# Two-layer conditioned transformer with attention, spatial gating, Fourier mixing and feed-forward

A Trainium2 kernel in Tile, and a series of changes to it. Each change is traced through the code, then its result is given.

The `Builder` methods record every operation in a `Plan` instead of issuing it. `Plan.place()` walks the recorded ops in program order, gives each tile, except those of `const` and `dram`, a slot of its class (34 for `A`, 3 for `raw`, 8 for `bank` and so on), and collects for each op the earlier ops it depends on, including the accesses of the tile that last had the slot. `Plan.order()` is a list scheduler: it models the five engines with `cost` and `LATENCY` and returns one sequence. `emit()` issues the ops in that sequence, with one tag of `bufs=1` for each slot. The matrix products of `mm3_step` and `down_steps` run as three float32r products of high and low parts into PSUM banks, which the scalar and vector engines read out into SBUF.

## The inputs

The reference program's inputs, by name, type and shape:

~~~text
x: float32 [1, 256, 1024]
c: float32 [1, 1024]
ctx: float32 [1, 256, 1024]
c_ctx: float32 [1024]
w_ada: float32 [2, 1024, 6144]
b_ada: float32 [2, 6144]
w_in: float32 [2, 1024, 6144]
q_gain: float32 [2, 128]
k_gain: float32 [2, 128]
sgu_ln_g: float32 [2, 512]
sgu_ln_b: float32 [2, 512]
w_spatial: float32 [2, 8, 128, 128]
b_spatial: float32 [2, 8, 128]
w_br_attn: float32 [2, 1024, 1024]
w_br_sgu: float32 [2, 512, 1024]
w_br_fourier: float32 [2, 512, 1024]
w_out: float32 [2, 1024, 1024]
ln1_g: float32 [2, 1024]
ln1_b: float32 [2, 1024]
w_up: float32 [2, 1024, 5632]
w_down: float32 [2, 2816, 1024]
ln2_g: float32 [2, 1024]
ln2_b: float32 [2, 1024]
~~~

## The kernel

This version passes the check below. Parts that the changes do not touch are left out, as marked.

~~~python
import heapq
from contextlib import ExitStack
import numpy as np
import concourse.bass as bass
import concourse.tile as tile
from concourse import mybir
from concourse.masks import make_identity
F32 = mybir.dt.float32
F32R = mybir.dt.float32r
BF16 = mybir.dt.bfloat16
AF = mybir.ActivationFunctionType
ALU = mybir.AluOpType
AX = mybir.AxisListType
PSUM = bass.MemoryType.PSUM
DRAM = bass.MemoryType.DRAM
D = 1024
KD = 8
DEPTH = 2
SEQ = 256
HD = 128
NQ = 8
NKV = 2
SGW = 512
FH = 2816
KF = FH // 128
ALPHA = float((2 * DEPTH) ** 0.25)
EPS = 1e-6
SCALE = float(HD ** -0.5)
GELU_C = float(np.sqrt(2.0 / np.pi))
GELU_A = 0.044715
AHEAD = 4
CLASSES = {"A": 34, "raw": 3, "whi": 3, "wlo": 3, "s": 10, "st": 64, "bank": 8, "const": 0, "dram": 0}
class View:
    def __init__(self, tile, idx, steps):
        self.tile, self.idx, self.steps = tile, idx, steps
    @property
    def shape(self):
        return [128] + list(self.idx.shape[1:])
    def _then(self, idx, *step):
        return View(self.tile, idx, self.steps + (step,))
    def __getitem__(self, key):
        return self._then(self.idx[key], "__getitem__", key)
    def bitcast(self, dt):
        return self._then(self.idx, "bitcast", dt)
    def unsqueeze(self, axis):
        return self._then(np.expand_dims(self.idx, axis), "unsqueeze", axis)
    def to_broadcast(self, shape):
        return self._then(np.broadcast_to(self.idx, [1] + list(shape[1:])), "to_broadcast", shape)
    def split(self, d):
        return self._then(self.idx.reshape(1, -1, d), "rearrange", "p (h d) -> p h d", d)
    def flat(self):
        return self._then(self.idx.reshape(1, -1), "rearrange", "p h d -> p (h d)", None)
    def columns(self):
        return self._then(self.idx.reshape(1, -1, 128)[:, :, 0], "rearrange", "o (j p) -> p (o j)", None, 128)
    def real(self):
        a = self.tile.ap
        for what, arg, *more in self.steps:
            if what == "rearrange":
                sizes = dict(zip("dp", more))
                a = a.rearrange(arg, **{k: n for k, n in sizes.items() if n})
            else:
                a = getattr(a, what)(arg)
        return a
    def span(self):
        return int(self.idx.min()), int(self.idx.max())
class TileRef(View):
    def __init__(self, cls, shape, dt, name):
        super().__init__(self, np.arange(int(np.prod(shape[1:]))).reshape([1] + list(shape[1:])), ())
        self.cls, self.full, self.dt, self.name = cls, list(shape), dt, name
        self.ap = None
        self.before, self.reads, self.writes = [], [], []
        self.first = self.last = None
class Engine:
    def __init__(self, plan, name):
        self._plan, self._name = plan, name
    def __getattr__(self, method):
        return lambda *a, **k: self._plan.add(self._name, method, a, k)
class Plan:
    ENGINES = ("tensor", "vector", "scalar", "gpsimd", "sync")
    LATENCY = {"tensor": 0.2, "vector": 0.15, "scalar": 0.14, "gpsimd": 0.1, "sync": 2.0}
    def __init__(self, classes):
        self.classes = classes
        self.ops = []
        for e in self.ENGINES:
            setattr(self, e, Engine(self, e))
    def tile(self, cls, shape, dt, name):
        return TileRef(cls, shape, dt, name)
    def add(self, eng, method, args, kw):
        outs = [kw["out"] if "out" in kw else args[0]]
        if kw.get("accum_out") is not None:
            outs.append(kw["accum_out"])
        every = [a for a in (*args, *kw.values()) if isinstance(a, View)]
        ins = [a for a in every if not any(a is o for o in outs)]
        outs = [o for o in outs if isinstance(o, View)]
        self.ops.append((eng, method, args, kw, outs, ins, self.cost(eng, method, args, kw, outs, ins)))
    def cost(self, eng, method, args, kw, outs, ins):
        src = ins[0] if ins else outs[0]
        n = max(v.idx.size for v in (outs[0:1] or ins[0:1]))
        if eng == "tensor":
            if method == "transpose":
                return 0.107
            if kw["rhs"].tile.dt == F32R:
                return max(n, 256) / 2400 + 0.002
            return max(4 * n / 2400, 0.214)
        if eng == "scalar":
            c = src.idx.size / 1200 + (0.05 if src.tile.cls == "bank" else 0.093)
            c += 0.18 if isinstance(kw.get("scale"), View) else 0
            return c + (0.093 if kw.get("accum_out") is not None else 0)
        if eng == "vector":
            n = max(v.idx.size for v in (*outs[:1], *ins))
            wide = [v for v in ins if v.idx.size > 8]
            fast = (method in ("tensor_scalar", "tensor_copy") and len(wide) == 1
                    and wide[0].tile.cls != "bank")
            return n / (1920 if fast else 960) + 0.07
        if eng == "gpsimd":
            return n / 440 + 0.1 if n > 64 else 0.4 + 0.19 * max(0, n - 1)
        return max(0.45, 128 * n * 4 / 360e3)
    def place(self):
        for i, (_, _, _, _, outs, ins, _) in enumerate(self.ops):
            for v in (*outs, *ins):
                t = v.tile
                if t.first is None:
                    t.first = i
                t.last = i
        free = {c: list(range(n)) for c, n in self.classes.items() if n}
        held = {}
        self.deps = []
        for i, (_, _, _, _, outs, ins, _) in enumerate(self.ops):
            deps = set()
            tiles = {id(v.tile): v.tile for v in (*outs, *ins)}.values()
            for t in tiles:
                if t.first == i and t.cls in free:
                    if not free[t.cls]:
                        raise RuntimeError(f"no {t.cls} slot for {t.name}: {sorted(o.name for k, o in held.items() if k[0] == t.cls)}")
                    t.slot = free[t.cls].pop(0)
                    old = held.get((t.cls, t.slot, "old"))
                    if old is not None:
                        t.before = [j for j, _, _ in old.reads + old.writes]
                    held[t.cls, t.slot] = t
            for v in ins:
                a, b = v.span()
                deps.update(j for j, x, y in v.tile.writes if x <= b and a <= y)
            for v in outs:
                a, b = v.span()
                t = v.tile
                deps.update(t.before)
                deps.update(j for j, x, y in t.writes + t.reads if x <= b and a <= y)
                t.reads = [r for r in t.reads if not (a <= r[1] and r[2] <= b)]
                t.writes = [r for r in t.writes if not (a <= r[1] and r[2] <= b)]
            for v in outs:
                v.tile.writes.append((i, *v.span()))
            for v in ins:
                if v.tile.cls != "const" or v.tile.name != "idn":
                    v.tile.reads.append((i, *v.span()))
            deps.discard(i)
            self.deps.append(deps)
            for t in tiles:
                if t.last == i and t.cls in free:
                    free[t.cls].append(t.slot)
                    held[t.cls, t.slot, "old"] = held.pop((t.cls, t.slot))
    def order(self):
        n = len(self.ops)
        users = [[] for _ in range(n)]
        waits = [len(d) for d in self.deps]
        for i, d in enumerate(self.deps):
            for j in d:
                users[j].append(i)
        ready = [0.0] * n
        self.start = [0.0] * n
        avail = {e: [] for e in self.ENGINES}
        future = {e: [] for e in self.ENGINES}
        clock = {e: 0.0 for e in self.ENGINES}
        for i in range(n):
            if not waits[i]:
                heapq.heappush(future[self.ops[i][0]], (0.0, i))
        out = []
        while len(out) < n:
            best = None
            for e in self.ENGINES:
                t = clock[e]
                if not avail[e]:
                    if not future[e]:
                        continue
                    t = max(t, future[e][0][0])
                if best is None or t < best[0]:
                    best = (t, e)
            t, e = best
            while future[e] and future[e][0][0] <= t:
                heapq.heappush(avail[e], heapq.heappop(future[e])[1])
            i = heapq.heappop(avail[e])
            c = self.ops[i][6]
            clock[e] = t + c
            self.start[i] = t
            out.append(i)
            for u in users[i]:
                lat = 0.0 if self.ops[u][0] == e == "tensor" else self.LATENCY[e]
                if self.ops[u][0] == "tensor" and e != "tensor":
                    lat += 0.12
                ready[u] = max(ready[u], t + c + lat)
                waits[u] -= 1
                if not waits[u]:
                    heapq.heappush(future[self.ops[u][0]], (ready[u], u))
        self.span = max(clock.values())
        return out
    def emit(self, nc, pools):
        self.place()
        for i in self.order():
            eng, method, args, kw, outs, ins, _ = self.ops[i]
            for v in (*outs, *ins):
                t = v.tile
                if t.ap is None:
                    tag = f"{t.cls}{t.slot}" if t.cls in self.classes and self.classes[t.cls] else t.name
                    t.ap = pools[t.cls].tile(t.full, t.dt, name=t.name, tag=tag)
            real = lambda a: a.real() if isinstance(a, View) else a
            getattr(getattr(nc, eng), method)(*map(real, args), **{k: real(a) for k, a in kw.items()})
class HL:
    def __init__(self, hi, lo):
        self.hi, self.lo = hi, lo
    def cols(self, a, b):
        return HL(self.hi[:, a:b], self.lo[:, a:b])
class Builder:
    def __init__(self, plan, io):
        self.nc, self.io = plan, io
        self.half = None
        self.ada_queue = []
        self.gate_rows = {}
        self.bg = []
        self.rate = 0.0
        self.credit = 0.0
    def a_tile(self, shape, dt, name):
        return self.nc.tile("A", shape, dt, name)
    def s_tile(self, shape, name, dt=F32):
        return self.nc.tile("s", shape, dt, name)
    def st(self, shape, name):
        return self.nc.tile("st", shape, F32, name)
    def bank(self, tag, shape, name):
        return self.nc.tile("bank", shape, F32, name)
    def const(self, shape, name):
        return self.nc.tile("const", shape, F32, name)
    def feats(self, n, N, name):
        out, tiles = [], []
        if N == 512:
            for i in range(n):
                t = self.a_tile([128, 2, 512], F32R, f"{name}{i}")
                out.append(HL(t[:, 0, :], t[:, 1, :]))
                tiles.append(t)
        else:
            for i in range(0, n, 2):
                t = self.a_tile([128, 2, 2, 256], F32R, f"{name}{i}")
                for j in range(min(2, n - i)):
                    out.append(HL(t[:, j, 0, :], t[:, j, 1, :]))
                tiles.append(t)
        return out, tiles
    def tick(self):
        self.credit += self.rate
        while self.credit >= 1.0:
            self.credit -= 1.0
            self.bg_step()
    def bg_step(self):
        while self.bg:
            try:
                next(self.bg[0])
                return True
            except StopIteration:
                self.bg.pop(0)
        return False
    def bg_drain(self):
        while self.bg_step():
            pass
        self.credit = 0.0
    def load_w(self, src, shape, resident=False):
        nc = self.nc
        raw = self.nc.tile("raw", shape, F32, "raw")
        nc.sync.dma_start(raw, src)
        if resident:
            hi = self.a_tile(shape, F32R, "rhi")
            lo = self.a_tile(shape, F32R, "rlo")
        else:
            hi = self.nc.tile("whi", shape, F32R, "whi")
            lo = self.nc.tile("wlo", shape, F32R, "wlo")
        nc.scalar.activation(hi, raw, AF.Copy)
        nc.vector.tensor_tensor(lo, raw, hi.bitcast(F32), op=ALU.subtract)
        return hi, lo
    def row_bc(self, src, n, name):
        t = self.a_tile([128, n], F32, name)
        self.nc.sync.dma_start(t, src.to_broadcast([128, n]))
        return t
    def const_hl(self, src, shape, name):
        raw = self.nc.tile("raw", [128] + shape, F32, "rawc")
        self.nc.sync.dma_start(raw, src)
        t = self.a_tile([128, 2] + shape, F32R, name)
        d = HL(t[:, 0], t[:, 1])
        self.split_sbuf(d, raw)
        return d, t
    def mm3(self, out, pairs, tick=False):
        n = len(pairs)
        for i, (l, r) in enumerate(pairs):
            self.mm3_step(out, l, r, i == 0, i == n - 1)
            if tick:
                self.tick()
    def mm3_step(self, out, l, r, first, last):
        mm = self.nc.tensor.matmul
        mm(out, lhsT=l.hi, rhs=r.hi, start=first, stop=False)
        mm(out, lhsT=l.hi, rhs=r.lo, start=False, stop=False)
        mm(out, lhsT=l.lo, rhs=r.hi, start=False, stop=last)
    def split_psum(self, dst, src):
        self.nc.scalar.activation(dst.hi, src, AF.Copy)
        self.nc.vector.tensor_tensor(dst.lo, src, dst.hi.bitcast(F32), op=ALU.subtract)
    split_sbuf = split_psum
    def rpow(self, src, n, name):
        r = self.st([128, n], name)
        self.nc.gpsimd.tensor_tensor(r, src, self.mhalf[:, 0:n], op=ALU.pow)
        return r
    def ln_stats(self, x, width, eps):
        nc = self.nc
        nchunk = width // 512
        st = self.st([128, nchunk, 6], f"bst{nchunk}")
        for i in range(nchunk):
            nc.vector.bn_stats(st[:, i], x[:, i * 512:(i + 1) * 512])
        mv = self.st([128, 2], "mv")
        nc.vector.bn_aggr(mv, st)
        ve = self.st([128, 1], "ve")
        nc.vector.tensor_scalar(ve, mv[:, 1:2], eps, None, op0=ALU.add)
        rs = self.rpow(ve, 1, "rstd")
        return mv[:, 0:1], rs
    def sum_stats(self, x, sm, tag):
        nc = self.nc
        nm = self.st([128, 1], "nm" + tag)
        nc.vector.tensor_scalar(nm, sm, -1.0 / D, None, op0=ALU.mult)
        dump = self.s_tile([128, D], "sqd", BF16)
        ss = self.st([128, 1], "ss" + tag)
        nc.scalar.activation(dump, x, AF.Square, bias=nm, accum_out=ss)
        nc.vector.tensor_scalar(ss, ss, 1.0 / D, EPS, op0=ALU.mult, op1=ALU.add)
        return nm, self.rpow(ss, 1, "rs" + tag)
    def setup(self):
        nc, io = self.nc, self.io
        self.idn = nc.tile("const", [128, 128], F32, "idn")
        self.mhalf = self.const([128, 8], "mhalf")
        nc.gpsimd.memset(self.mhalf, -0.5)
        self.ccol = self.const([128, KD, 2], "ccol")
        nc.sync.dma_start(self.ccol, io["c_col"])
        self.bada = self.const([128, DEPTH, 48], "bada")
        nc.sync.dma_start(self.bada, io["b_ada"])
    def silu_setup(self):
        nc, io = self.nc, self.io
        self.silc = self.const([128, KD, 2], "silc")
        th = self.st([128, KD, 2], "th16")
        nc.scalar.activation(th, self.ccol, AF.Tanh, scale=0.5)
        nc.vector.scalar_tensor_tensor(self.silc, th, 1.0, self.ccol, op0=ALU.add, op1=ALU.mult)
        nc.vector.tensor_scalar(self.silc, self.silc, 0.5, None, op0=ALU.mult)
        self.silb = []
        for s in range(2):
            cb = self.const([128, D], f"silb{s}")
            nc.sync.dma_start(cb, io["c_row"][s:s + 1, :].to_broadcast([128, D]))
            for h in range(2):
                c = cb[:, h * 512:(h + 1) * 512]
                t2 = self.s_tile([128, 512], "thb")
                nc.scalar.activation(t2, c, AF.Tanh, scale=0.5)
                nc.vector.scalar_tensor_tensor(c, t2, 1.0, c, op0=ALU.add, op1=ALU.mult)
            self.silb.append(cb)
        self.mod = {}
        for l in range(DEPTH):
            for s in range(2):
                self.mod[l, s] = self.const([128, 48], f"mod{l}{s}")
    def ada_tile(self, l, j, streams, raw=None):
        nc = self.nc
        if raw is None:
            raw = self.nc.tile("raw", [128, D], F32, "raw")
            nc.sync.dma_start(raw, self.io["w_ada_t"][l, j])
        for s in streams:
            dump = self.s_tile([128, D], "dump", BF16)
            nc.vector.scalar_tensor_tensor(dump, raw, 0.5, self.silb[s], op0=ALU.mult, op1=ALU.mult,
                                           accum_out=self.mod[l, s][:, j:j + 1])
    def ada_fin(self, l, g, s):
        nc = self.nc
        m = self.mod[l, s][:, g * 8:(g + 1) * 8]
        b = self.bada[:, l, g * 8:(g + 1) * 8]
        if g in (1, 4):
            nc.vector.scalar_tensor_tensor(m, m, 1.0, b, op0=ALU.add, op1=ALU.add)
        elif g in (2, 5):
            nc.vector.tensor_tensor(m, m, b, op=ALU.add)
            nc.vector.tensor_scalar(m, m, 0.5, None, op0=ALU.mult)
            d = nc.tile("dram", [1, D], F32, f"gate{l}{g}{s}")
            nc.sync.dma_start(d.columns(), m)
            self.gate_rows[l, g, s] = d
        else:
            nc.vector.tensor_tensor(m, m, b, op=ALU.add)
    def ada_enqueue(self, l, g, streams):
        for j in range(8):
            self.ada_queue.append(lambda j=j: self.ada_tile(l, g * 8 + j, streams))
        def fin():
            for s in streams:
                self.ada_fin(l, g, s)
        self.ada_queue.append(fin)
    def ada_step(self, n=1):
        for _ in range(n):
            if self.ada_queue:
                self.ada_queue.pop(0)()
    def normalise(self, x, xn, sm=None):
        nc = self.nc
        nb = self.st([128, 1], "nb_n")
        if sm is None:
            mu, rs = self.ln_stats(x, D, EPS)
            nc.vector.scalar_tensor_tensor(nb, mu, -1.0, rs, op0=ALU.mult, op1=ALU.mult)
        else:
            nm, rs = self.sum_stats(x, sm, "n")
            nc.vector.tensor_tensor(nb, nm, rs, op=ALU.mult)
        nc.scalar.activation(xn, x, AF.Identity, scale=rs, bias=nb)
    def mod_feature(self, xns, f, l, g, s, dst):
        nc = self.nc
        p = self.bank("tr", [128, 256], "trp")
        for i, xn in enumerate(xns):
            nc.tensor.transpose(p[:, i * 128:(i + 1) * 128], xn[:, f * 128:(f + 1) * 128], self.idn)
        m = self.mod[l, s]
        sh, sc = m[:, g * 8 + f:g * 8 + f + 1], m[:, (g + 1) * 8 + f:(g + 1) * 8 + f + 1]
        nc.scalar.activation(dst.hi, p, AF.Identity, scale=sc, bias=sh)
        a = self.s_tile([128, 256], "moda")
        nc.scalar.activation(a, p, AF.Identity, scale=sc, bias=sh)
        nc.vector.tensor_tensor(dst.lo, a, dst.hi.bitcast(F32), op=ALU.subtract)
# ... lines 420 to 437 left out
    def rope_tables(self, l):
        nc, io = self.nc, self.io
        g = self.const([128, 2, 128], f"qkg{l}")
        for i in range(2):
            nc.sync.dma_start(g[:, i], io["qk_gain"][l, i:i + 1, :].to_broadcast([128, HD]))
        cs = self.s_tile([128, 2, 2, 128], "ropecs")
        nc.sync.dma_start(cs, io["rope"])
        T = self.a_tile([128, 2, 2, 2, 128], F32, "ropeT")
        for i in range(2):
            for a in range(2):
                nc.vector.tensor_tensor(T[:, i, a], cs[:, a], g[:, i:i + 1, :].to_broadcast([128, 2, 128]), op=ALU.mult)
        return g, T
    def qk_gain_rope(self, src, nh, dst, which, stream, idx):
# ... lines 451 to 461 left out
        nc.vector.tensor_tensor(b, s4, T[:, which, 1, idx:idx + 1, :].to_broadcast(bc), op=ALU.mult)
        nc.gpsimd.tensor_tensor(d4[:, :, 0:64], a[:, :, 0:64], b[:, :, 64:128], op=ALU.subtract)
        nc.gpsimd.tensor_tensor(d4[:, :, 64:128], b[:, :, 0:64], a[:, :, 64:128], op=ALU.add)
    def rms(self, src, nh, name):
        nc = self.nc
        sq = self.s_tile([128, 128], "rmssq", BF16)
        ss = self.st([128, nh], "rmsss")
        for h in range(nh):
            nc.scalar.activation(sq, src[:, h * 128:(h + 1) * 128], AF.Square, accum_out=ss[:, h:h + 1])
        nc.vector.tensor_scalar(ss, ss, 1.0 / HD, EPS, op0=ALU.mult, op1=ALU.add)
        return self.rpow(ss, nh, name)
    def gelu2(self, src, dst):
        nc = self.nc
        sq = self.s_tile([128, 512], "gsq")
        nc.scalar.activation(sq, src, AF.Square, scale=float(np.sqrt(GELU_A)))
        nc.vector.scalar_tensor_tensor(sq, sq, 1.0, src, op0=ALU.add, op1=ALU.mult)
        nc.scalar.activation(sq, sq, AF.Tanh, scale=GELU_C)
        nc.vector.scalar_tensor_tensor(dst, sq, 1.0, src, op0=ALU.add, op1=ALU.mult)
    def attention(self, A, head, stream):
# ... lines 481 to 484 left out
        V, N = A["V"], A["N"]
# ... lines 486 to 509 left out
        for t in range(2):
            p = probs[t]
            tp = self.bank("tr", [128, nk, 128], "tpp")
            for k in range(nk):
                nc.tensor.transpose(tp[:, k], p[:, k * 128:(k + 1) * 128], self.idn)
            self.split_psum(HL(ph[:, :, t * 128:(t + 1) * 128], pl[:, :, t * 128:(t + 1) * 128]), tp)
        yield
# ... lines 517 to 539 left out
    def heads_to_feature(self, toks, n, dst, off=0):
        nc = self.nc
        N = len(toks) * 128
        for h in range(n):
            tp = self.bank("tr", [128, N], "thp")
            for i, q in enumerate(toks):
                nc.tensor.transpose(tp[:, i * 128:(i + 1) * 128], q[:, h * 128:(h + 1) * 128], self.idn)
            self.split_psum(dst[off + h], tp)
    def spatial(self, l, streams, v2, u2, gT, wsp, bsp, own):
        nc = self.nc
        for s in streams:
            for half in range(2):
                b = self.bank("at", [128, 4, 2, 64], "sgp")
                for gi in range(4):
                    g = half * 4 + gi
                    nc.tensor.matmul(b[:, gi], lhsT=wsp[:, g], rhs=v2[s][:, :, g * 64:(g + 1) * 64], start=True, stop=True)
                for gi in range(4):
                    g = half * 4 + gi
# ... lines 558 to 560 left out
            for f in range(4):
                tp = self.bank("tr", [128, 256], "sgt")
                for i in range(2):
                    nc.tensor.transpose(tp[:, i * 128:(i + 1) * 128], u2[s][:, i, f * 128:(f + 1) * 128], self.idn)
                d = gT[f].cols(s * 256, s * 256 + 256)
                nc.scalar.activation(d.hi, tp, AF.Copy, scale=0.5)
# ... lines 567 to 569 left out
    def fourier(self, N, streams, ft, fT, fTt, dt, dc, own):
# ... lines 571 to 574 left out
        for s in streams:
            for gp in range(2):
# ... lines 577 to 580 left out
                A = self.a_tile([128, 2, 2, 256], F32R, "foa")
# ... lines 582 to 610 left out
    def merge(self, l, j, t, own, aT, gT, fT, N, dst):
# ... lines 612 to 621 left out
        a, b, c = (x[0] for x in t)
        nc.gpsimd.tensor_tensor(a, a, b, op=ALU.add)
        nc.vector.tensor_tensor(c, c, a, op=ALU.add)
        for s, d in enumerate(dst):
            self.split_sbuf(d, c[:, s * 256:s * 256 + 256])
    def down_steps(self, banks, lhs, whi, wlo, first, last):
        mm = self.nc.tensor.matmul
        c = [slice(0, 512), slice(512, 1024)]
        for h in range(2):
            mm(banks[h], lhsT=lhs.hi, rhs=whi[:, c[h]], start=first, stop=False)
            mm(banks[h], lhsT=lhs.hi, rhs=wlo[:, c[h]], start=False, stop=False)
        for h in range(2):
            mm(banks[h], lhsT=lhs.lo, rhs=whi[:, c[h]], start=False, stop=last)
    def proj_pair(self, w, nk, src, done, tail=2, each=None):
# ... lines 636 to 638 left out
        W = {}
# ... lines 640 to 651 left out
    def gated(self, banks, gate):
        y = self.a_tile([128, D], F32, "y")
        for h in range(2):
            c = slice(h * 512, (h + 1) * 512)
            self.nc.vector.tensor_tensor(y[:, c], banks[h], gate[:, c], op=ALU.mult)
        return y
    def add_norm(self, y, x, ln):
        nc = self.nc
        sm = self.st([128, 1], "smp")
        nc.vector.scalar_tensor_tensor(y, x, ALPHA, y, op0=ALU.mult, op1=ALU.add, accum_out=sm)
        nm, rs = self.sum_stats(y, sm, "p")
        nc.vector.scalar_tensor_tensor(y, y, nm, ln[0], op0=ALU.add, op1=ALU.mult)
        sx = self.st([128, 1], "smx")
        nc.vector.scalar_tensor_tensor(x, y, rs, ln[1], op0=ALU.mult, op1=ALU.add, accum_out=sx)
        return sx
    def gate_row(self, l, g, s):
        t = self.a_tile([128, D], F32, f"grow{s}")
        self.nc.sync.dma_start(t, self.gate_rows[l, g, s].to_broadcast([128, D]))
        return t
    def ln_rows(self, l, i):
        return [self.row_bc(self.io["ln"][l, 2 * i + k:2 * i + k + 1, :], D, f"lnrow{k}") for k in range(2)]
# ... lines 673 to 685 left out
    def mixer(self, l, hx, hx_tiles, hc, res_x, pre=None, after_q0=None, after_q1=None):
# ... lines 687 to 689 left out
        T = 2 * len(streams)
        N = 128 * T
        self.rope = self.rope_tables(l)
        def lhs(i):
            if i < T:
                return lambda k: hx[k].cols(i * 128, i * 128 + 128)
            return lambda k: hc()[k].cols((i - 2) * 128, (i - 2) * 128 + 128)
        A = {"N": N, "last": streams[-1], "aT": [], "at": []}
        def kv_block():
# ... lines 699 to 701 left out
            V = A["V"] = [HL(vt[i // 2][:, i % 2, 0], vt[i // 2][:, i % 2, 1]) for i in range(4)]
            ktok = self.a_tile([128, 4, 256], F32, "ktok")
            def evac(i, ps):
                rk = self.rms(ps[:, 0:256], 2, "rk")
                kn = self.s_tile([128, 2, 128], "kn")
                nc.vector.tensor_tensor(kn, ps[:, 0:256].split(128),
                                        rk.unsqueeze(2).to_broadcast([128, 2, 128]), op=ALU.mult)
                self.qk_gain_rope(kn.flat(), 2, ktok[:, i], 1, i // 2, i % 2)
                self.split_psum(V[i], ps[:, 256:512])
# ... lines 711 to 714 left out
        def q_block(b):
            qt = [self.a_tile([128, 2, 512], F32, "qtok") for _ in range(T // 2)]
            qtok = [qt[i // 2][:, i % 2] for i in range(T)]
            def evac(i, ps):
                rq = self.rms(ps, 4, "rq")
                nc.vector.tensor_scalar(rqs[i][:, 4 * b:4 * b + 4], rq, SCALE, None, op0=ALU.mult)
                self.qk_gain_rope(ps, 4, qtok[i], 0, i // 2, i % 2)
            self.z_block(l, 1 + b, [lhs(i) for i in range(T)], evac)
            o, ts = self.feats(4, N, f"qT{b}")
            A["qT"] += o
            A["qt"] += ts
            self.heads_to_feature(qtok, 4, o)
# ... lines 727 to 743 left out
        for i in range(2):
            nc.sync.dma_start(lnrow[:, i], io["sgu_ln"][l, i:i + 1, :].to_broadcast([128, SGW]))
        v2 = {s: self.a_tile([128, 2, 512], F32, f"v2_{s}") for s in streams}
        def v_evac(i, ps):
            d = v2[i // 2][:, i % 2]
            self.gelu2(ps, d)
            mu, rs = self.ln_stats(d, 512, 4 * EPS)
            nc.vector.scalar_tensor_tensor(d, d, mu, lnrow[:, 0], op0=ALU.subtract, op1=ALU.mult)
            nc.vector.scalar_tensor_tensor(d, d, rs, lnrow[:, 1], op0=ALU.mult, op1=ALU.add)
# ... lines 753 to 755 left out
        wsp = self.a_tile([128, 8, 128], F32, "wsp")
        nc.sync.dma_start(wsp, io["w_sp"][l])
        bsp = self.const([128, 8], f"bsp{l}")
        nc.sync.dma_start(bsp, io["b_sp"][l])
        ftt = [self.a_tile([128, 2, 512], F32R, f"ft{i}") for i in range(T)]
        ft = [HL(t[:, 0], t[:, 1]) for t in ftt]
# ... lines 762 to 787 left out
    def modulated(self, ys, l, g, s, dst, c0):
        for f in range(KD):
            self.mod_feature(ys, f, l, g, s, dst[f].cols(c0, c0 + 256))
    def run(self):
# ... lines 792 to 795 left out
        def load_x(s):
            for i in range(2):
                t = self.a_tile([128, D], F32, f"x0{s}{i}")
                nc.sync.dma_start(t, src[s][i])
                xs[s, i] = t
        first = {}
        def load_first(f):
            if f < KD:
                w = self.a_tile([128, KD, 128], F32, "wsh")
                nc.sync.dma_start(w, io["w_ada_s"][f])
                r = self.a_tile([128, D], F32, "wsc")
                nc.sync.dma_start(r, io["w_ada_t"][0, 8 + f])
                first[f] = (w, r)
        load_x(0)
# ... lines 810 to 820 left out
        def pre(f):
# ... lines 822 to 824 left out
            for k in range(KD):
                nc.tensor.matmul(p, lhsT=w[:, k], rhs=self.silc[:, k], start=k == 0, stop=k == KD - 1)
            for s in range(2):
                nc.vector.tensor_tensor(self.mod[0, s][:, f:f + 1], p[:, s:s + 1], self.bada[:, 0, f:f + 1], op=ALU.add)
# ... lines 829 to 844 left out
        for s in range(2):
            grow[s] = self.gate_row(0, 2, s)
            for i in range(2):
                res[s][i] = self.a_tile([128, D], F32, f"res{s}{i}")
                nc.sync.dma_start(res[s][i], src[s][i])
        h2, h2t = self.feats(8, 512, "h2")
        NH = 3
        wres = []
        def load_up(k):
            if 2 <= k < 2 + NH:
                wres.append([self.load_w(io["w_up"][0, k - 2, i], [128, KD, 128], resident=True) for i in range(2)])
# ... lines 856 to 865 left out
        def hid_alloc(j):
            if j % 2 == 0:
                for s in range(2):
                    o, ts = self.feats(2, 256, f"hid{s}{j}")
                    hid[s].extend(o)
                    hidt[s].extend(ts)
# ... lines 872 to 895 left out
        def after_q0():
            for i in range(2):
                sxc = self.add_norm(y[1][i], res[1][i], ln)
                self.normalise(res[1][i], y[1][i], sxc)
        def after_q1():
            hn[1], hnt[1] = self.feats(8, 256, "hc")
            self.modulated(y[1], 1, 0, 1, hn[1], 0)
# ... lines 903 to 906 left out
        def done(i, b):
            y[i] = self.gated(b, grow)
            sx = self.add_norm(y[i], res[0][i], ln)
            self.normalise(res[0][i], y[i], sx)
# ... lines 911 to 919 left out
        def finish(i, b):
            yi = self.gated(b, grow)
            self.add_norm(yi, res[0][i], ln)
            nc.sync.dma_start(io["out"][i], res[0][i])
        self.proj_pair(io["w_down"][1], KF, hid, finish, tail=7)
def lay_out(inputs):
    g = {k: np.asarray(v) for k, v in inputs.items()}
    L = DEPTH
# ... lines 928 to 962 left out
    cs = np.stack([np.tile(np.cos(ang), (1, 2)), np.tile(np.sin(ang), (1, 2))])
# ... lines 964 to 973 left out
def build(arrays):
    import concourse.bacc as bacc
    nc = bacc.Bacc("TRN2", target_bir_lowering=False, num_devices=1)
    io = {k: nc.dram_tensor(f"in_{k}", v.shape, F32, kind="ExternalInput").ap() for k, v in arrays.items()}
    io["out"] = nc.dram_tensor("out_0", (2, 128, D), F32, kind="ExternalOutput").ap()
# ... lines 979 to 981 left out
    with tile.TileContext(nc) as tc, ExitStack() as ctx, tc.manual_schedule():
        sb = ctx.enter_context(tc.tile_pool(name="sb", bufs=1))
        ps = ctx.enter_context(tc.tile_pool(name="ps", bufs=1, space=PSUM))
        dr = ctx.enter_context(tc.tile_pool(name="dr", bufs=1, space=DRAM))
        b.idn.ap = sb.tile([128, 128], F32, name="idn", tag="idn")
# ... lines 987 to 989 left out
def kernel(**inputs):
    from concourse.bass_utils import run_bass_kernel_spmd
    arrays = lay_out(inputs)
    nc = build(arrays)
    r = run_bass_kernel_spmd(nc, [{f"in_{k}": v for k, v in arrays.items()}], core_ids=[0])
    return r.results[0]["out_0"].reshape(1, SEQ, D)
~~~

## The check

Each version is built for the chip and then run in the instruction-level simulator with its race detector on. The run must end, and the outputs must be finite and agree with the reference within bounds. A version can fail by a data race (a PSUM bank conflict among them), a semaphore race, a deadlock, NaN or inf, wrong values, a read of memory that it has not written, or a refusal by the build. The simulator fills memory that was never written with NaN and refuses most reads of bytes that still belong to an earlier tile. Tile gives a tile its slot at its first write; tiles of one tag take their slots in the order in which the code first writes them, while other ready work may be reordered; a deadlock over slots is found when the kernel is built.

## Change 1, to the kernel above

~~~diff
--- before.py
+++ after.py
@@ -77,7 +77,7 @@
         return lambda *a, **k: self._plan.add(self._name, method, a, k)
 class Plan:
     ENGINES = ("tensor", "vector", "scalar", "gpsimd", "sync")
-    LATENCY = {"tensor": 0.2, "vector": 0.15, "scalar": 0.14, "gpsimd": 0.1, "sync": 2.0}
+    LATENCY = {"tensor": 0.2, "vector": 0.19, "scalar": 0.07, "gpsimd": 0.2, "sync": 2.0}
     def __init__(self, classes):
         self.classes = classes
         self.ops = []
@@ -166,7 +166,6 @@
             for j in d:
                 users[j].append(i)
         ready = [0.0] * n
-        self.start = [0.0] * n
         avail = {e: [] for e in self.ENGINES}
         future = {e: [] for e in self.ENGINES}
         clock = {e: 0.0 for e in self.ENGINES}
@@ -190,12 +189,9 @@
             i = heapq.heappop(avail[e])
             c = self.ops[i][6]
             clock[e] = t + c
-            self.start[i] = t
             out.append(i)
             for u in users[i]:
                 lat = 0.0 if self.ops[u][0] == e == "tensor" else self.LATENCY[e]
-                if self.ops[u][0] == "tensor" and e != "tensor":
-                    lat += 0.12
                 ready[u] = max(ready[u], t + c + lat)
                 waits[u] -= 1
                 if not waits[u]:
~~~

The change sets new `LATENCY` values for vector, scalar and gpsimd, drops the extra 0.12 on edges into the tensor engine, and removes `self.start`. Two things are to be checked: whether `order()` still releases each op only after every op in its `deps` has been appended to `out`, and whether no remaining code reads `self.start`.

In `order()`, `waits = [len(d) for d in self.deps]` counts one for each dependency, and `place()` records only ops of smaller index, so the dependencies hold no cycle. An op enters `future` at the start only if `waits[i]` is 0, and later only after `waits[u] -= 1` has run for each dependency, each time after `out.append(i)`. `lat` enters `ready` alone, which is a heap key. The values 0.19, 0.07 and 0.2 and the missing 0.12 move an op among ready ops and never over a dependency. Slot reuse is a dependency too: `deps.update(t.before)` stands at every write.

`self.start` stood in two lines of `order()`, the list of zeros and the store of `t`. The pick reads `clock`, `avail` and `future`. `emit()` runs `for i in self.order():` and indexes `self.ops` by the returned list, and its slot tags come from `t.slot`, set earlier in `place()`. The emitted sequence needs no start time. Every wait in it points to an earlier op, so no circle forms.

Verdict: it passes the check.

Result: the version passed the check.

## Change 2, to the kernel above

~~~diff
--- before.py
+++ after.py
@@ -194,8 +194,6 @@
             out.append(i)
             for u in users[i]:
                 lat = 0.0 if self.ops[u][0] == e == "tensor" else self.LATENCY[e]
-                if self.ops[u][0] == "tensor" and e != "tensor":
-                    lat += 0.12
                 ready[u] = max(ready[u], t + c + lat)
                 waits[u] -= 1
                 if not waits[u]:
~~~

The change removes the 0.12 that `order()` added to the modelled latency when a tensor op depends on an op of another engine. Two things are to be checked: whether every order that the new `ready` times can produce still respects `deps`, and whether `deps` alone keeps all accesses of a slot's earlier tile ahead of the writes of its next tile.

The term entered `lat`, and `lat` enters only `ready[u] = max(ready[u], t + c + lat)`. An op is pushed into `future` when `waits[u]` reaches 0, which takes one decrement for each member of its `deps`, made after that member's `out.append(i)`. A smaller `ready` lets the tensor engine take an op sooner among ops already pushed. Every sequence that results is a topological order of `deps`.

A `trp` tile in `mod_feature` has two transposes as writes, columns 0 to 127 and 128 to 255, and two activations as reads. When its bank passes on, `t.before` holds these four ops, and `deps.update(t.before)` adds them to the deps of both transposes of the next `trp`. Accesses that the filters on `t.reads` and `t.writes` drop lie inside the span of the write that drops them, so they are dependencies of that write and stay ordered through it. Reads of the new tile depend on its writes. A tag's next tile is therefore written after the last access of the earlier one, and no modelled time takes part in that.

Verdict: it passes the check.

Result: the version passed the check.

## Change 3, to the kernel above

~~~diff
--- before.py
+++ after.py
@@ -143,7 +143,6 @@
             for v in outs:
                 a, b = v.span()
                 t = v.tile
-                deps.update(t.before)
                 deps.update(j for j, x, y in t.writes + t.reads if x <= b and a <= y)
                 t.reads = [r for r in t.reads if not (a <= r[1] and r[2] <= b)]
                 t.writes = [r for r in t.writes if not (a <= r[1] and r[2] <= b)]
~~~

The change removes the line in `place()` that adds `t.before`, the recorded accesses of a slot's previous tile, to the dependencies of each op that writes the new tile. Two things are to be checked: whether the remaining `deps` order a slot's old accesses before its new tile's writes, and whether `order()` emits tiles of one tag in the sequence in which `place()` assigned them.

A new tile starts with empty `reads` and `writes`, and for the tile that it writes an op's `deps` now draws on these alone. In `mod_feature` each transpose into `p` depends only on its `xn`. No entry orders the activations that read an old `trp` before the transposes of the next one on its bank.

`place()` frees a bank after its tile's last op in program order, so one of 8 banks passes from a `trp` A to a later feature's B. First-half transposes need only `xns[0]` and cost 0.107 each. Second halves need `xns[1]`, whose `Identity` activation costs 1024/1200 + 0.093 + 0.18 = 1.126. `order()` emits B's first half ahead of A's second half.

B's transpose waits for the tag's single slot, which A holds. A is released after its two activations. They read all 256 columns and need A's second transpose. The ops are issued inside `tc.manual_schedule()`, which makes each engine issue its instructions in the order written, so A's second transpose stands behind B's first. The circle is closed.

Verdict: it deadlocks.

Result: the version deadlocked.

~~~text
DeadlockException: Deadlock detected!
Tile trp_142 (needed by I-143, InstMatmult from kernel.py::214) is waiting for a slot of tag 'bank4' of pool 'ps' (bufs=1); all of that tag's slots are held by trp_130.
Tile raw_447 (needed by I-448, InstDMACopy from kernel.py::214) is waiting for a slot of tag 'raw0' of pool 'sb' (bufs=1); all of that tag's slots are held by raw_312.
If the tiles on a line above must be live at the same time, raise bufs= for their tag or give some of them another tag.
  line 992, in kernel: nc = build(arrays)
  line 981, in build: with tile.TileContext(nc) as tc, ExitStack() as ctx, tc.manual_schedule():
~~~

## Change 4, to the kernel above

~~~diff
--- before.py
+++ after.py
@@ -135,7 +135,7 @@
                     t.slot = free[t.cls].pop(0)
                     old = held.get((t.cls, t.slot, "old"))
                     if old is not None:
-                        t.before = [j for j, _, _ in old.reads + old.writes]
+                        deps.update(j for j, _, _ in old.reads + old.writes)
                     held[t.cls, t.slot] = t
             for v in ins:
                 a, b = v.span()
~~~

The change adds the previous tile's recorded accesses to the `deps` of the op that first names the new tile, instead of storing them in `t.before` for every write. Two things are to be checked: whether `order()` emits no other write of the new tile before that op, and whether `old.reads + old.writes` still covers every access that must precede the slot's reuse.

The op that first names a `trp` is the transpose of `xns[0]` into columns 0 to 127 of `p`, and it alone receives the old tile's accesses. `t.before` stays empty, and the transpose of `xns[1]` into columns 128 to 255 overlaps no recorded span. It depends only on its `xn`, so `order()` can emit it while the first transpose still waits. The lists are complete: an access filtered out was a dependency of the write that removed it.

Let a bank pass from `trp` A to `trp` B. The second transposes of all features are ready together once `xns[1]` is normalised, at 0.107 each. A's activations need `sh`, which `pre` forms with eight matmuls on `w`. `load_first` brings `w` and another tile for each feature, each 128 * 1024 * 4 / 360e3 = 1.456, so these matmuls follow the burst.

B's second transpose waits for the one slot. A holds it until its activations run; they wait for `sh`. The matmuls for `sh` stand behind B's transpose, and `tc.manual_schedule()` makes the tensor engine issue its instructions in the order written. Neither can move.

Verdict: it deadlocks.

Result: the version deadlocked.

~~~text
DeadlockException: Deadlock detected!
Tile trp_148 (needed by I-149, InstMatmult from kernel.py::215) is waiting for a slot of tag 'bank4' of pool 'ps' (bufs=1); all of that tag's slots are held by trp_130.
Tile raw_422 (needed by I-423, InstDMACopy from kernel.py::215) is waiting for a slot of tag 'raw0' of pool 'sb' (bufs=1); all of that tag's slots are held by raw_296.
If the tiles on a line above must be live at the same time, raise bufs= for their tag or give some of them another tag.
  line 993, in kernel: nc = build(arrays)
  line 982, in build: with tile.TileContext(nc) as tc, ExitStack() as ctx, tc.manual_schedule():
~~~

## Change 5, on top of change 1

~~~diff
--- before.py
+++ after.py
@@ -135,7 +135,7 @@
                     t.slot = free[t.cls].pop(0)
                     old = held.get((t.cls, t.slot, "old"))
                     if old is not None:
-                        t.before = [j for j, _, _ in old.reads + old.writes]
+                        deps.update(j for j, _, _ in old.reads + old.writes)
                     held[t.cls, t.slot] = t
             for v in ins:
                 a, b = v.span()
~~~

The change puts the old tile's recorded accesses into the `deps` of the op at which the new tile takes its slot, and no longer fills `t.before`. Two things are to be checked: whether every later write of the new tile is ordered after those accesses under the current `LATENCY`, and whether tiles of one tag are first written in the order `place()` assumed.

The `LATENCY` table sets only when a pushed op is ready; what must precede it is `deps`. Old accesses now go into `deps` of the op with `t.first == i` alone, and `t.before` keeps its initial empty list. `mod_feature` writes `p` twice, columns 0 to 127 from `xns[0]` and 128 to 255 from `xns[1]`. The spans are disjoint, so the second transpose depends on neither the first nor the old tile, and is ready 0.07 after the activation that makes `xns[1]`.

`place()` assumed that a `trp` A on a bank ends before the next one, B, begins. `order()` emits B's second transpose while B's first still waits for A's activations. Those need `sh`, from `pre`'s eight matmuls at 0.214 or more each, on a `w` loaded at 1.456 beside a second tile per feature; they follow the 0.107 transposes.

B's second transpose is its tile's first write and waits for the tag's one slot. A holds it until its activations run, and they wait for matmuls queued behind that transpose. `tc.manual_schedule()` makes the tensor engine issue its instructions in the order written, so the circle holds.

Verdict: it deadlocks.

Result: the version deadlocked.

~~~text
DeadlockException: Deadlock detected!
Tile trp_148 (needed by I-149, InstMatmult from kernel.py::211) is waiting for a slot of tag 'bank4' of pool 'ps' (bufs=1); all of that tag's slots are held by trp_130.
Tile raw_422 (needed by I-423, InstDMACopy from kernel.py::211) is waiting for a slot of tag 'raw0' of pool 'sb' (bufs=1); all of that tag's slots are held by raw_297.
If the tiles on a line above must be live at the same time, raise bufs= for their tag or give some of them another tag.
  line 989, in kernel: nc = build(arrays)
  line 978, in build: with tile.TileContext(nc) as tc, ExitStack() as ctx, tc.manual_schedule():
~~~
